# A change to a kernel

A Trainium2 kernel in raw Bass. Each change is traced through the code before it is run; then its result is given, and at the end why.

## The inputs

From the reference program:

~~~python
D_MODEL = 1024
BATCH = 1
SEQ = 1024
DEPTH = 2
DEC_BATCH = 8
DEC_SEQ = 1
PAST_LEN = 4096
PAGE_SIZE = 128
HEAD_DIM = 64
ROT_DIM = HEAD_DIM // 4
ROPE_THETA = 500000.0
DILATED_GROUPS = ((128, 1), (512, 4), (2048, 16))
N_GROUPS_A = len(DILATED_GROUPS)
N_HEADS_A = D_MODEL // HEAD_DIM
N_HEADS_B = D_MODEL // HEAD_DIM
N_KV_HEADS_B = 2
GQA_B = N_HEADS_B // N_KV_HEADS_B
WINDOW_B = 128
BLOCK_B = 128
D_FF = 2816
CONV_W = 3
N_MIXERS = 2
N_LAYERS_A = (DEPTH + 1) // 2
N_LAYERS_B = DEPTH // 2
ALPHA = (2.0 * DEPTH) ** 0.25
BETA = (8.0 * DEPTH) ** -0.25
LN_EPS = 1e-5
NEG_INF = -1e30
SCALE = 1.0 / math.sqrt(HEAD_DIM)
kernel_name = "hybrid_dilated_swa_sink_convffn_step"
~~~

The reference program's inputs, by name, type and shape:

~~~text
x_prompt: float32 [1, 1024, 1024]
x_sample: float32 [8, 1, 1024]
cache_a1: float32 [1, 8, 2, 128, 16, 64]
cache_a2: float32 [1, 8, 2, 512, 16, 64]
cache_a3: float32 [1, 8, 2, 2048, 16, 64]
cache_b: float32 [1, 8, 2, 128, 2, 64]
state_ffn: float32 [2, 8, 2, 2816]
w_qkv_a: float32 [1, 1024, 9216]
w_o_a: float32 [1, 1024, 1024]
w_qkv_b: float32 [1, 1024, 1280]
b_qkv_b: float32 [1, 1280]
sinks_b: float32 [1, 16]
w_o_b: float32 [1, 1024, 1024]
b_o_b: float32 [1, 1024]
w_up: float32 [2, 1024, 5632]
conv_w: float32 [2, 3, 2816]
conv_b: float32 [2, 2816]
w_down: float32 [2, 2816, 1024]
ln_g: float32 [2, 2, 1024]
ln_b: float32 [2, 2, 1024]
~~~

## The kernel

This version passes the check below. Parts that the changes do not touch are left out, as marked.

~~~python
import math
from contextlib import ExitStack
import numpy as np
import concourse.bass as bass
from concourse import mybir
F32 = mybir.dt.float32
F32R = mybir.dt.float32r
ALU = mybir.AluOpType
ACT = mybir.ActivationFunctionType
AX_X = mybir.AxisListType.X
P = 128
D = 1024
SEQ = 1024
NS = 8
T = SEQ + NS
PAST = 4096
HD = 64
# ... lines 18 to 21 left out
NG = len(GROUPS)
# ... lines 23 to 31 left out
KT = D // P
PAIRS = NH // 2
QT = SEQ // P
# ... lines 35 to 37 left out
CW = 352
KEYS = 128
def f32(ap):
    return ap.bitcast(F32)
def need(eng, sem, count):
    if isinstance(count, int) and count <= 0:
        return
    eng.wait_ge(sem, count)
# ... lines 46 to 55 left out
def take(ap, i):
    if isinstance(i, int):
        return ap[i]
    flat = ap[bass.ds(i, 1)]
# ... lines 60 to 63 left out
    pe.matmul(out, w_hi, x_hi, start=first, stop=False)
    pe.matmul(out, w_hi, x_lo, start=False, stop=False)
    return pe.matmul(out, w_lo, x_hi, start=False, stop=last)
# ... lines 67 to 91 left out
def pair_tokens(ap, g, s):
    if g == 0:
        return ap[:, 2 * P * s:2 * P * (s + 1)].rearrange("p (i q) -> p i q", i=2)
    if g == 1:
        return class_major(ap, g)[:, s, :].rearrange("p (i q) -> p i q", i=2)
# ... lines 97 to 103 stand in the diff
        def sb(name, shape, dt=F32):
            return ctx.enter_context(nc.sbuf_tensor("a_" + name, shape, dt))
        def ps(name):
# ... lines 107 to 114 stand in the diff
        mask = sb("mask", [P, 2 * P])
        mask3 = sb("mask3", [P, P])
        ident = sb("ident", [P, P])
        ev = sb("ev", [P, 2, CW])
        rot = sb("rot", [P, CW])
# ... lines 120 to 126 stand in the diff
        sr = sb("sr", [16, 2, NG, P])
        mt = sb("mt", [16, P])
# ... lines 129 to 135 left out
        with ExitStack() as lent:
            def sb_lent(name, shape, dt=F32R):
                return lent.enter_context(nc.sbuf_tensor("a_" + name, shape, dt))
            w_hi = sb_lent("w_hi", [P, 2, KT, P])
            w_lo = sb_lent("w_lo", [P, 2, KT, P])
# ... lines 141 to 151 left out
        s_const, s_xhi, s_xlo, s_sel, s_zero = (sem(x) for x in ("const", "xhi", "xlo", "selr", "zero"))
        x_in = [sem(f"x_in{i}") for i in range(KT)]
        w_in = [sem("w_in0"), sem("w_in1")]
        s_whi, s_wlo, s_gemm, s_evac = (sem(x) for x in ("whi", "wlo", "gemm", "evac"))
        s_shuf, s_t1, s_t2, s_qp, s_kq = (sem(x) for x in ("shuf", "t1", "t2", "qp", "kq"))
        kq_out = [sem("kq_out0"), sem("kq_out1")]
        s_vout, s_vtr, s_vev = (sem(x) for x in ("vout", "vtr", "vev"))
        s_scores, s_masked, s_probs, s_ptr, s_pt, s_pv, s_oev = (
            sem(x) for x in ("scores", "masked", "probs", "ptr", "pt", "pv", "oev"))
# ... lines 161 to 166 stand in the diff
            sem("d_" + x) for x in ("min", "exp", "step", "norm", "tr", "pts", "dn", "fin", "pn", "om", "ot"))
        k_unit = units_kv[:, 8]
        ring = [units_kv[:, k] for k in (9, 10, 11, 12)] + [raw[:, 0]]
        ring += [units_kv[:, k] for k in (0, 2, 4, 5, 1, 3, 8, 6, 7)]
        ring += [x.rearrange("p (a f) -> p a f", a=KT) for x in (
# ... lines 172 to 177 stand in the diff
        vs = flat[:, 0:192].rearrange("p (g m s) -> p g m s", g=NG, m=PAIRS)
        sel_h, sel_b, nmx, den = rot[:, 0:128], rot[:, 128:132], rot[:, 132:134], rot[:, 134:136]
        own = rot[:, 136:168].rearrange("p (m s) -> p m s", m=PAIRS)
# ... lines 181 to 188 left out
        dn = vt[:, 776:968].rearrange("p (h g m s) -> p h g m s", h=2, g=NG, m=PAIRS)
# ... lines 190 to 196 stand in the diff
        kc = KEYS + 1
        key_cols = pv_bank[:, 2 * P:4 * P].rearrange("p (h k) -> p h k", h=2)
        own_cols = gb[1][:, 0:2 * NG].rearrange("p (h g) -> p h g", h=2)
        units = [(g, b) for half in range(2) for g in range(NG) for b in range(4 * half, 4 * half + 4)]
# ... lines 201 to 206 stand in the diff
        def attends(u):
# ... lines 208 to 235 left out
        def fetch_stats(queue, q, arrived, *which):
            need(queue, s_stout, q * 16)
            for w in which:
                src = dram["st_scr"][w * 48:(w + 1) * 48, :].rearrange("(g h j) i -> g (h j i)", g=NG, h=2)
                queue.dma_start(sr[:, w, 0, :], src[0].rearrange("(r i) -> r i", i=P)).then_inc(arrived, 16)
                for h in range(2):
                    row = src[1, h * SEQ:(h + 1) * SEQ].rearrange("(c b j i) -> b j c i", c=4, b=2, i=32)
                    for b in range(2):
                        queue.dma_start(
                            sr[8 * h + 4 * b:8 * h + 4 * b + 4, w, 1, :].rearrange("j (c i) -> j c i", c=4),
                            row[b]).then_inc(arrived, 16)
                    row = src[2, h * SEQ:(h + 1) * SEQ].rearrange("(c j i) -> j c i", c=16, i=8)
                    queue.dma_start(sr[8 * h:8 * h + 8, w, 2, :].rearrange("j (c i) -> j c i", c=16),
                                   row).then_inc(arrived, 16)
# ... lines 250 to 256 stand in the diff
        def _(sp_e):
            def load_block(b):
                need(sp_e, s_wlo, b - 1)
                sp_e.dma_start(raw[:, b % 2], dram["w_a"][b].rearrange("p (k c) -> p k c", k=KT)).then_inc(w_in[b % 2], 16)
# ... lines 261 to 267 left out
            for dst, name in ((cos, "cos"), (sin, "sin"), (mask, "mask_a"), (mask3, "mask_c"), (ident, "ident")):
                sp_e.dma_start(dst[:, :], dram[name]).then_inc(s_const, 16)
# ... lines 270 to 279 left out
            def load_value(i):
# ... lines 281 to 298 left out
                    sp_e.wait_ge(s_ptr, 2 * (NU + i - 16))
# ... lines 300 to 306 stand in the diff
                if r < 3:
# ... lines 308 to 310 left out
            def body(u, i, s):
                q, g = pair_group(i)
                if attends(u):
                    roll(u)
                    if s == 0:
                        need(sp_e, s_evac, 9 * (i + 1))
                        sp_e.dma_start(dram["vT"][g][q * P:(q + 1) * P, :], vt[:, :]).then_inc(s_vout, 16)
# ... lines 318 to 340 left out
            sp_e.wait_ge(s_wlo, NB)
            sp_e.dma_start(diag, dram["diag0"]).then_inc(s_ddiag, 16)
            for k in (11, 14, 12, 13):
                load_value(k)
# ... lines 345 to 355 stand in the diff
        @block.scalar
        def _(act):
            def split_w(b):
                act.wait_ge(w_in[b % 2], 16 * (b // 2 + 1))
                need(act, s_gemm, 3 * (b - 1))
                act.copy(w_hi[:, b % 2], raw[:, b % 2]).then_inc(s_whi, 1)
            split_w(0)
            for i in range(KT):
                act.wait_ge(x_in[i], 16)
                act.copy(x_hi[:, i, :], o[:, (i % 6) // NG, i % NG, :]).then_inc(s_xhi, 1)
# ... lines 366 to 387 left out
            def evacuate_o(u):
# ... lines 389 to 394 left out
                src = pv_bank[:, 0:2 * P].rearrange("p (i q) -> p i q", i=2)
# ... lines 396 to 733 left out
        def _(pe):
# ... lines 735 to 766 left out
            def scores(u):
# ... lines 768 to 773 left out
                for j in range(2):
                    t, w0 = 2 * s + j, first_key(u, j)
                    for h in range(2):
                        rows = slice(HD * h, HD * h + HD)
# ... lines 778 to 780 left out
            def weigh_values(u):
# ... lines 782 to 786 left out
                for j in range(2):
                    need(pe, s_pt, 2 * u + j + 1)
                    b0 = first_key(u, j) // P
                    for b in range(b0, 2):
                        kt = 2 * s + j - 1 + b
                        for h in range(2):
                            c, rows = (2 * b + h) * P, slice(HD * h, HD * h + HD)
# ... lines 794 to 886 left out
            def value_four(n, x):
                half, g = divmod(n, NG)
# ... lines 889 to 901 stand in the diff
                    last.then_inc(s_val, 1)
            def spread_own():
                pe.wait_ge(s_dn, 1)
                pe.wait_ge(s_pt, 2 * NU)
                for half in range(2):
                    for g in range(NG):
                        dst = pt_bank[1][:, g * PAIRS * NS:(g + 1) * PAIRS * NS].rearrange("p (m s) -> p m s", s=NS)
                        last = pe.matmul(dst[:, :, 4 * half:4 * half + 4], sel_h, dn[:, half, g], start=True, stop=True)
                last.then_inc(s_dfin, 1)
            def gather_heads(half, part):
                pe.wait_ge(s_dom, half + 1)
                dst = pv_bank[:, 0:PAIRS * NS].rearrange("p (m s) -> p m s", s=NS)
# ... lines 914 to 938 left out
RING = 3
# ... lines 940 to 962 left out
def norm_block(stage, what, at):
# ... lines 964 to 966 left out
    if stage == 0:
        return end + 2 + at + (1 if what == "var" else 0)
    if what == "affine":
        at += 0.5
    return (26, 66)[stage - 1] + int(2 * at) if stage < NCH else end + 2 + int(2 * at)
def norm_steps(b):
    for stage in range(N_STAGES - 1):
# ... lines 974 to 993 stand in the diff
            return ctx.enter_context(nc.sbuf_tensor(f"t{layer}_" + name, shape, dt))
        def sem(name):
            return semaphore(nc, f"t{layer}_" + name, sems)
        g_bank, u_bank, z_bank, mean_bank, var_bank = banks[0:2], banks[2:4], banks[4:6], banks[6], banks[7]
        biased = layer == 1
# ... lines 999 to 1010 stand in the diff
        gtail = sb("gtail", [P, FT, 2 + NS])
        state = sb("state", [P, FT, 2, NS])
# ... lines 1013 to 1025 stand in the diff
        s_mean, s_zc, s_sq, s_red, s_var, s_sd, s_rstd, s_norm, s_xhi, s_y, s_yodd, s_ln, s_out = (
            sem(x) for x in ("mean", "zc", "sq", "red", "var", "sd", "rstd", "norm", "xhi", "y", "yodd", "lnd", "out"))
        def unit(c, m):
            return FT * c + m
# ... lines 1030 to 1038 stand in the diff
            return banks[z_index(kind, c, m) % 6] if kind == "o" else z_bank[m % 2]
        def before_in_bank(kind, c, m):
# ... lines 1041 to 1059 left out
        def stored(stage):
            return final and stage >= NCH
        def o_part(c, q):
# ... lines 1063 to 1069 stand in the diff
        def two(ap, k, n):
            return ap[:, 2 * k:2 * k + 2, 0:n]
# ... lines 1072 to 1074 left out
        def _(sp):
            def source(kind, m, j):
# ... lines 1077 to 1080 left out
                if kind == "p":
                    return dram["w_b"][AHEAD[m]]
# ... lines 1083 to 1091 stand in the diff
            def load_w(b):
                kind, c, m, j = slots[b]
# ... lines 1094 to 1109 stand in the diff
                        sp.dma_start(dst, dram[name][layer]).then_inc(s_const, 16)
                if kind == "o" and m == 5 and c + 1 < NCH:
                    for q in range(4):
                        load_o(c + 1, q)
                if stored(stage_of("d", c - 1)) and kind == "g" and m == 14:
                    store_y = c - 1
                    off, n = CHUNKS[store_y]
                    need(sp, s_y, KT * (NCH + store_y + 1))
# ... lines 1118 to 1124 stand in the diff
                sp.dma_start(views["nsink"], dram["sinks"].partition_broadcast(P)).then_inc(s_next, 16)
            need(sp, s_save, NCH * FT)
            sp.dma_start(dram["gT"][layer], gtail[:, :, :]).then_inc(s_out, 16)
            if final:
                off, n = CHUNKS[NCH - 1]
                for k in range(KT // 2):
                    need(sp, s_y, KT * (N_STAGES - 1) + k + 1)
                    need(sp, s_yodd, k + 1)
                    sp.dma_start(two(dram["yT"].rearrange("(m p) t -> p m t", p=P)[:, :, off:off + n], k, n),
                                 two(z[(N_STAGES - 1) % 2], k, n)).then_inc(s_out, 16)
            need(sp, s_out, 16 * (1 + NCH - 1 + KT // 2 if final else 1))
            if not final:
                sp.wait_ge(s_next, 16 * 6)
        @block.scalar
# ... lines 1139 to 1150 stand in the diff
                need(act, s_blk, b)
                act.activation(out_bank("o", c, m)[:, 0:n], out_bank("o", c, m)[:, 0:n], ACT.Identity,
# ... lines 1153 to 1157 left out
            def high_h(c, m):
                n = CHUNKS[c][1]
                act.wait_ge(s_mul, unit(c, m) + 1)
                act.copy(hidden(h_hi, m, n), acc[:, unit(c, m) % 3, 0:n]).then_inc(s_hhi, 1)
# ... lines 1162 to 1235 left out
                norm(N_STAGES - 1, what, k)
# ... lines 1237 to 1243 stand in the diff
                pool.wait_ge(s_whi, b + 1 - ready)
                pool.tensor_tensor(w_lo[:, b % RING, cols], raw[:, b % RING, cols],
                                   f32(w_hi[:, b % RING, cols]), ALU.subtract).then_inc(s_wlo[0], 1)
# ... lines 1247 to 1258 left out
            def low_h(c, m):
                n = CHUNKS[c][1]
                pool.wait_ge(s_hhi, unit(c, m) + 1)
                pool.tensor_tensor(hidden(h_lo, m, n), acc[:, unit(c, m) % 3, 0:n], f32(hidden(h_hi, m, n)),
                                   ALU.subtract).then_inc(s_hlo, 1)
            def norm(stage, what, k):
                n, zp, part = CHUNKS[stage % NCH][1], stage % 2, stage // NCH
                if what == "affine" and stored(stage) and stage == N_STAGES - 1:
                    m = 2 * k + 1
                    pool.wait_ge(s_norm, 4 * stage + k + 1)
                    pool.tensor_scalar(z[zp][:, m, 0:n], z[zp][:, m, 0:n], ln[:, part, 0, m:m + 1],
                                       ln[:, part, 1, m:m + 1], ALU.mult, ALU.add).then_inc(s_yodd, 1)
                if what == "affine" and not stored(stage):
                    for m in (2 * k, 2 * k + 1):
# ... lines 1273 to 1280 stand in the diff
                    low_h(c, m - 2)
                if kind == "d" and m == 0 and j == 0:
                    low_h(c, FT - 2)
                if b % 2 == 0 and ready <= b + 2 < N_BLOCKS:
                    split(b + 2)
# ... lines 1286 to 1289 left out
                if kind == "g":
                    if c == 0 and m == 0:
                        pool.wait_ge(s_set, 1)
# ... lines 1293 to 1315 left out
        def _(dve):
            def split(b):
# ... lines 1318 to 1324 stand in the diff
                dve.tensor_tensor(lo, src, f32(hi), ALU.subtract).then_inc(s_olo, 1)
            def residual(kind, c, m):
                zi, (off, n) = z_index(kind, c, m), CHUNKS[c]
                stage = stage_of(kind, c)
                dst = z[stage % 2][:, m, 0:n]
# ... lines 1330 to 1349 left out
            def convolve(c, m):
# ... lines 1351 to 1357 left out
                if c == NCH - 1:
                    ins = dve.scalar_tensor_tensor(out=acc[:, unit(c, m) % 3, k:n], in0=gbuf[:, mp, 2 + k:2 + n], scalar=tap(m, 2),
                                                   in1=state[:, m, 0, :], op0=ALU.mult, op1=ALU.add)
                chain(c, m, 0, ins)
                ins = dve.scalar_tensor_tensor(out=a, in0=gbuf[:, mp, 1:1 + k], scalar=tap(m, 1), in1=a,
# ... lines 1363 to 1414 left out
            def sample_rows():
                taps_of = lambda i: taps[:, :, i].unsqueeze(2).broadcast_to((P, FT, NS))
                old, new = state[:, :, 0, :], state[:, :, 1, :]
                dve.tensor_tensor(old, old, taps_of(0), ALU.mult).then_inc(s_rows, 1)
                dve.wait_ge(s_rows, 1)
                dve.tensor_tensor(old, old, taps_of(3), ALU.add)
                dve.tensor_tensor(new, new, taps_of(1), ALU.mult).then_inc(s_rows, 1)
                dve.wait_ge(s_rows, 2)
# ... lines 1423 to 1428 stand in the diff
            for b in range(n_blocks):
                kind, c, m, j = slots[b]
                if b % 2 == 1 and ready <= b + 2 < n_blocks:
                    split(b + 2)
# ... lines 1433 to 1454 left out
        def _(pe):
            def keep_busy(n):
# ... lines 1457 to 1463 stand in the diff
                if kind == "o":
                    if m == 0 and c > 0:
                        pe.wait_ge(s_olo, 4 * (c - staged) + 4)
                    need(pe, s_z, before_in_bank(kind, c, m) + 1)
                    return out_bank(kind, c, m), h_hi[c % 2][:, 0:KT, 0:n], h_lo[c % 2][:, 0:KT, 0:n]
# ... lines 1469 to 1486 left out
                return z_bank[m % 2], h_hi[part][:, a:a + nk, 0:n], h_lo[part][:, a:a + nk, 0:n]
            def multiply(b):
                kind, c, m, j = slots[b]
# ... lines 1490 to 1495 stand in the diff
                        pe.wait_ge(s_olo, kt // 2 + 1)
                    cols = slice(kt * P, (kt + 1) * P)
                    last = product(pe, out[:, 0:n], w_hi[:, wp, cols], w_lo[:, wp, cols], xh[:, kt], xl[:, kt],
                                   first and kt == 0, last_block and kt == nk - 1)
                last.then_inc(s_blk, 1)
            def project_ahead(b):
                i, wp = slots[b][2], b % RING
                pe.wait_ge(s_wlo[b % 2], lowered(b))
                for c in range(2):
# ... lines 1505 to 1507 left out
                    for kt in range(KT):
                        cols = slice(kt * P, (kt + 1) * P)
# ... lines 1510 to 1516 left out
            def norm(stage, what):
                n = CHUNKS[stage % NCH][1]
                if what == "mean":
                    if stage == 0:
# ... lines 1521 to 1531 stand in the diff
                multiply(b)
            for b in range(N_BLOCKS, n_blocks):
                project_ahead(b)
# ... lines 1535 to 1541 stand in the diff
        def sb(name, shape, dt=F32):
            return ctx.enter_context(nc.sbuf_tensor("b_" + name, shape, dt))
# ... lines 1544 to 1550 stand in the diff
        o_hi, o_lo = o_first
        k_hi = sb("k_hi", [P, SEQ], F32R)
        k_lo = sb("k_lo", [P, SEQ], F32R)
        q_hi = sb("q_hi", [P, 3, SEQ], F32R)
        q_lo = sb("q_lo", [P, 3, SEQ], F32R)
        v = sb("v", [P, QT, NKV_B, HD])
        ev = sb("ev", [P, 2, CW])
# ... lines 1558 to 1565 stand in the diff
        ts = sb("ts", [P, 3, 2, 2])
# ... lines 1567 to 1570 left out
        vb = raw[:, 2, :].rearrange("p (b f) -> p b f", b=NS)
# ... lines 1572 to 1579 stand in the diff
        pn, ot2 = (t2[:, a:a + PAIRS * NS].rearrange("p (m s) -> p m s", m=PAIRS) for a in (0, PAIRS * NS))
# ... lines 1581 to 1584 left out
        kd = raw[:, 0, :].rearrange("p (b k) -> p b k", b=NS)
        flat_ev = ev[:, :, :].rearrange("p a b -> p (a b)")
        om, pts = (flat_ev[:, a:a + 2 * P].rearrange("p (h c) -> p h c", h=2) for a in (0, 2 * P))
        kc = KEYS + 1
        gb = banks[6:8]
        gemm_bank = gb[0]
        s_bank, pt_bank, v_bank = banks[0:2], banks[2:4], banks[4:6]
        s_prep, s_vt = sem("prep"), sem("vt")
        w_in = [sem("w_in0"), sem("w_in1")]
        s_whi, s_wlo, s_gemm, s_evac = (sem(x) for x in ("whi", "wlo", "gemm", "evac"))
# ... lines 1595 to 1613 left out
        HELD = (0, 2, 1, 3)
# ... lines 1615 to 1656 left out
        def _(sp_e):
# ... lines 1658 to 1664 left out
            def store_o(n):
                need(sp_e, s_oev, PER * (n + 1))
                sp_e.dma_start(dram["o_scr"][n * P:(n + 1) * P, CW:SEQ], o[:, n % 2, :]
                               ).then_inc(o_out[n % 2] if n < PAIRS - 2 else s_stored, 16)
            def prepare(b):
                need(sp_e, s_wlo, NBLK - 4 if b == RING - 1 else NBLK - 3 + RING - 1 - b)
                sp_e.dma_start(raw[:, 1], dram["w_o1"][b]).then_inc(w_in[1], 16)
            load(3)
            load(4)
# ... lines 1674 to 1681 stand in the diff
                store(r)
            sp_e.wait_ge(s_vout, 16)
            sp_e.dma_start(vs[:, :], dram["vT_b"][:, SEQ:T]).then_inc(s_dvs, 16)
            def cached_keys():
                sp_e.wait_ge(s_wlo, NBLK - 3)
# ... lines 1687 to 1705 left out
        def _(act):
            def split(b):
                act.wait_ge(w_in[slot(b)], 16 * ((b - 3) // 2 + 1))
                act.wait_ge(s_gemm, b - 1 if b < 5 else 3 * (b - 3))
                act.copy(w_hi[:, slot(b)], raw[:, slot(b)]).then_inc(s_whi, 1)
# ... lines 1711 to 1714 left out
            def evacuate_v(ch):
# ... lines 1716 to 1718 left out
                src = (v_bank + gb)[ch]
                act.activation(vt[:, off:off + width], src[:, 0:width], ACT.Identity, bias=bias[:, AHEAD[V]:AHEAD[V] + 1]).then_inc(s_vt, 1)
            def evacuate(r):
                off, width, n = tokens(r)
                b = WEIGHTS[TURNS[r][0]]
                src = banks[HELD[r]] if r < 4 else gb[(r - 3) % 2]
# ... lines 1725 to 1729 left out
            def high(r):
# ... lines 1731 to 1734 left out
                elif n < width:
                    m = pair_of(r)
                    act.wait_ge(s_dz, 2)
                    for h in range(2):
                        rows = slice(HD * h, HD * h + HD)
# ... lines 1740 to 1747 left out
            def evacuate_o(s):
                n, j = divmod(s, PER)
                need(act, s_pv, 2 * s + 2)
                src, a, b = weighed(s), 2 * j * P, 2 * (j + 1) * P
# ... lines 1752 to 1818 left out
            def split(b):
                need(pool, s_whi, b - 2)
                need(pool, s_wlo, b - 3)
                pool.tensor_tensor(w_lo[:, slot(b)], raw[:, slot(b)], f32(w_hi[:, slot(b)]), ALU.subtract).then_inc(s_wlo, 1)
# ... lines 1823 to 1868 left out
        def _(dve):
            swap = [i ^ (ROT // 2) if i < ROT else i for i in range(32)]
            def split(b):
                need(dve, s_whi, b - 2)
                dve.tensor_tensor(w_lo[:, slot(b)], raw[:, slot(b)], f32(w_hi[:, slot(b)]), ALU.subtract).then_inc(s_wlo, 1)
# ... lines 1874 to 1944 left out
            def normalise():
# ... lines 1946 to 1950 left out
                for half in range(2):
                    last = dve.tensor_scalar(probs[:, half, :], probs[:, half, :], dden[:, half:half + 1], None, ALU.mult)
                last.then_inc(s_dnorm, 1)
                dve.wait_ge(s_dnorm, 1)
                for half in range(2):
                    last = dve.tensor_scalar(dn[:, half], own[:, :, :], probs[:, half, KEYS:kc], None, ALU.mult)
                last.then_inc(s_dn, 1)
# ... lines 1958 to 1964 stand in the diff
                    last = dve.tensor_reduce(om2[:, half, :], om[:, half].rearrange("p (k d) -> p d k", k=NKV_B), op=ALU.add,
# ... lines 1966 to 1971 left out
            def finish_samples():
                dve.wait_ge(s_dfin, 1)
                src = gemm_bank[:, PAIRS * NS:2 * PAIRS * NS].rearrange("p (m s) -> p m s", s=NS)
                dve.tensor_tensor(ot[:, :, :], src, ot2, ALU.add).then_inc(s_dot, 1)
# ... lines 1976 to 1997 left out
        def _(pe):
            def chunk(c):
# ... lines 2000 to 2007 left out
                for kt in range(KT):
                    cols = slice(kt * P, (kt + 1) * P)
# ... lines 2010 to 2012 left out
            def part(n, j):
                for k in range(PART * j, PART * (j + 1)):
# ... lines 2015 to 2020 left out
                    cols = slice(kt * P, (kt + 1) * P)
# ... lines 2022 to 2026 left out
            def scores(s):
# ... lines 2028 to 2032 left out
                for i in range(2):
                    t, w0 = 2 * j + i, first_key(s, i)
                    for h in range(2):
                        rows = slice(64 * h, 64 * h + 64)
# ... lines 2037 to 2084 left out
            def value_products():
                pe.wait_ge(s_dpts, 1)
                pe.wait_ge(s_dn, 1)
                for half in range(2):
                    for j in range(4):
                        rows = slice(32 * j, 32 * j + 32)
                        pe.matmul(gemm_bank[rows, 2 * P + half * P:3 * P + half * P], pts[:, half, rows], vb[:, 4 * half + j, :],
# ... lines 2092 to 2098 stand in the diff
                dst = gemm_bank[:, PAIRS * NS:2 * PAIRS * NS].rearrange("p (m s) -> p m s", s=NS)
                for half in range(2):
                    for x in range(2):
                        rows = slice(HD * x, HD * x + HD)
                        last = pe.matmul(dst[rows, :, 4 * half:4 * half + 4], om2[:, half, :], own_x[:, x], start=True, stop=True)
# ... lines 2104 to 2130 left out
def roll_pieces(dram, it):
    pieces = []
    for g, rows in ((2, 8), (1, 1), (0, 1), (3, 1)):
        src, dst = (dram["cache_b"], dram["roll_b"]) if g == 3 else (dram[f"cache{g}"], dram[f"roll{g}"])
# ... lines 2135 to 2147 left out
ROLLS = 4 * (4 * (8 + 3)) + 2
# ... lines 2149 to 2166 stand in the diff
            sp.wait_ge(s_roll, 16 * ROLLS)
def shape_constants():
    f = np.float32
    pos = np.concatenate([np.arange(SEQ), np.full(NS, PAST)]).astype(f)
# ... lines 2171 to 2174 left out
    half = ROT // 2
# ... lines 2176 to 2198 left out
    own = lambda want: ((b4[:, None, None] == seqs) & want & real[:, None, None]).astype(f)
# ... lines 2200 to 2232 left out
    for layer, w_o in enumerate((w_o_a[0], w_o_b)):
# ... lines 2234 to 2249 left out
def kernel(**inputs):
# ... lines 2251 to 2254 left out
    dram = {k: nc.dram_tensor(k, v.shape, F32, kind="ExternalInput").ap() for k, v in ins.items()}
    dram.update({k: nc.dram_tensor(k, s, F32, kind="ExternalOutput").ap() for k, s in OUTPUTS.items()})
    dram.update({k: nc.dram_tensor(k, s, F32, kind="Internal").ap() for k, s in SCRATCH.items()})
# ... lines 2258 to 2275 left out
~~~

## The check

Each version is built for the chip and then run in the instruction-level simulator with its race detector on. The run must end, and the outputs must be finite and agree with the reference within bounds. A version can fail by a data race, a semaphore race, a deadlock, NaN or inf, wrong values, a read of memory that it has not written, or a refusal by the build. The simulator fills memory that was never written with NaN and refuses most reads of bytes that still belong to an earlier tile.

## Change 1, to the kernel above

~~~diff
--- before.py
+++ after.py
@@ -97,7 +97,15 @@
     return class_major(ap, g)[:, 4 * s:4 * s + 4, :].rearrange("p (i c) q -> p i c q", i=2)
 def pair_shape(ap, g):
     return ap.rearrange("p i (c q) -> p i c q", c=2) if g == 2 else ap
-def mixer_a(nc, x_hi, x_lo, dram, s_roll):
+FIRST_AT = (T, T + CW, T + 2 * CW, T + 3 * CW, T + 4 * CW, 4 * T, 0, 3 * T)
+def first_rows(rows, p, n):
+    if n == 1:
+        return rows[:, FIRST_AT[p]:FIRST_AT[p] + CW].unsqueeze(1)
+    step = FIRST_AT[p + 1] - FIRST_AT[p]
+    return rows[:, FIRST_AT[p]:FIRST_AT[p] + 2 * step].rearrange("p (a b) -> p a b", a=2)[:, :, 0:CW]
+def samples_out(rows):
+    return rows[:, 2 * KT * CW:2 * KT * CW + PAIRS * NS].rearrange("p (m s) -> p m s", m=PAIRS)
+def mixer_a(nc, x_hi, x_lo, raw_ring, rows, dram, s_roll, s_stored):
     ctx = ExitStack()
     sems = []
     with ctx:
@@ -107,8 +115,8 @@
             return ctx.enter_context(nc.psum_tensor("a_" + name, [P, 512], F32))
         def sem(name):
             return semaphore(nc, "a_" + name, sems)
-        raw = sb("raw", [P, 2, KT, P])
-        v = sb("v", [P, QT, P])
+        raw = raw_ring[:, 0:2].rearrange("p a (k c) -> p a k c", k=KT)
+        v = raw_ring[:, 2].rearrange("p (t f) -> p t f", t=QT)
         vt = sb("vt", [P, T])
         cos = sb("cos", [P, T])
         sin = sb("sin", [P, T])
@@ -120,7 +128,7 @@
         qp = sb("qp", [P, 2, CW])
         sp = sb("sp", [P, 2, 2, 2, 2 * P])
         pt = sb("pt", [P, 2, 4 * P])
-        o = sb("o", [P, 2, NG, T])
+        o = rows[:, :].rearrange("p (a g t) -> p a g t", a=2, g=NG)
         fbm = sb("fbm", [P, NG, P])
         st = sb("st", [P, 2, 96])
         stT = sb("stT", [96, P])
@@ -161,6 +169,7 @@
         s_sttr, s_stcp, s_stout, s_srin, s_dve, s_dd, s_mw, s_f, s_fb, s_fbm, s_fbr, s_oout = (
             sem(x) for x in ("sttr", "stcp", "stout", "srin", "dve", "dd", "mw", "f", "fb", "fbm", "fbr", "oout"))
         s_rep, s_lst, s_lcp = (sem(x) for x in ("replicas", "last_stats", "last_copied"))
+        s_rows = sem("rows_in")
         s_dcon, s_dvs, s_ddiag, s_qz, s_gz, s_qbd, s_key, s_val, s_kadd, s_ownk, s_own = (
             sem("d_" + x) for x in ("con", "vs", "diag", "qz", "gz", "qbd", "key", "val", "kadd", "ownk", "own"))
         s_dmin, s_dexp, s_dstep, s_dnorm, s_dtr, s_dpts, s_dn, s_dfin, s_dpn, s_dom, s_dot = (
@@ -172,6 +181,7 @@
             sin[:, 0:D], sp[:, 0].rearrange("p b c d -> p (b c d)"), sp[:, 1].rearrange("p b c d -> p (b c d)"),
             pt[:, :, :].rearrange("p a b -> p (a b)"))] + [v[:, :, :]]
         RD = len(ring)
+        REUSED = (0, 1, 2, 3, 5)
         d_in = [sem(f"d_unit{i}") for i in range(RD)]
         s_kin = sem("d_key_in")
         flat = ev[:, :, :].rearrange("p a b -> p (a b)")
@@ -190,7 +200,8 @@
         pts = vt[:, 0:768].rearrange("p (h g r) -> p h g r", h=2, g=NG)
         flat_qp = qp[:, :, :].rearrange("p a b -> p (a b)")
         pn = flat_qp[:, 0:192].rearrange("p (g m s) -> p g m s", g=NG, m=PAIRS)
-        ot, ot2 = (flat_qp[:, a:a + 64].rearrange("p (m s) -> p m s", m=PAIRS) for a in (192, 256))
+        ot2 = flat_qp[:, 256:320].rearrange("p (m s) -> p m s", m=PAIRS)
+        ot = samples_out(rows)
         om = cos[:, 0:D]
         diag = raw[:, 1].rearrange("p a b -> p (a b)")
         v_banks = gb, s_bank
@@ -201,6 +212,8 @@
         NI = PAIRS * NG
         NB = NI * 3
         NU = NI * SUPER
+        def unit_at(i):
+            return i if i < RD else REUSED[i - RD]
         def steps(body):
             for u in range(-SUPER, NU + 2):
                 body(u, u // SUPER, u % SUPER)
@@ -250,7 +263,8 @@
         def store_merged(queue, p, tiles=slice(0, QT)):
             cols = slice(tiles.start * P, tiles.stop * P)
             need(queue, s_fbr, 8 * p + tiles.stop)
-            queue.dma_start(dram["o_scr"][p * P:(p + 1) * P, cols], o[:, p % 2, 0, cols]).then_inc(s_oout, 16)
+            queue.dma_start(dram["o_scr"][p * P:(p + 1) * P, cols], o[:, p % 2, 0, cols]
+                            ).then_inc(s_oout if p < PAIRS - 1 else s_stored, 16)
         ctx.callback(clear, nc, sems)
         block = ctx.enter_context(nc.Block())
         @block.sync
@@ -300,7 +314,7 @@
                 elif i > 16:
                     sp_e.wait_ge(s_pv, 2 * NU)
                 src = dram[f"cache{g}"][b, 1].rearrange("(k s) f -> k s f", s=DIL[g])[:, 0, :]
-                sp_e.dma_start(ring[i % RD], src.rearrange("k (a f) -> k a f", a=KT)).then_inc(d_in[i % RD], 16)
+                sp_e.dma_start(ring[unit_at(i)], src.rearrange("k (a f) -> k a f", a=KT)).then_inc(d_in[unit_at(i)], 16)
             def store_turned(i1, r):
                 q1, g1 = pair_group(i1)
                 off, width = CHUNKS[r % 3]
@@ -345,11 +359,19 @@
             store_merged(sp_e, PAIRS - 2)
             for k in range(15, len(units)):
                 load_value(k)
+            sp_e.wait_ge(s_val, 2)
+            sp_e.dma_start(raw_ring[:, 0], dram["w_o0"][0]).then_inc(s_rows, 16)
+            sp_e.wait_ge(s_lst, 2)
+            sp_e.wait_ge(s_oout, 16 * (PAIRS - 1))
+            for p in range(6):
+                if p == 5:
+                    sp_e.wait_ge(s_fbr, 8 * (PAIRS - 1) + 3)
+                sp_e.dma_start(first_rows(rows, p, 1)[:, 0, :], dram["o_scr"][p * P:(p + 1) * P, 0:CW]).then_inc(s_rows, 16)
             for layer in range(2):
                 sp_e.dma_start(dram["roll_ffn"][layer], dram["ffn_rows"][layer, :, 1, :]).then_inc(s_roll, 16)
             sp_e.wait_ge(s_dot, 1)
-            sp_e.dma_start(dram["o_scr"].rearrange("(m p) s -> p m s", p=P)[:, :, SEQ:T], ot).then_inc(s_oout, 16)
-            sp_e.wait_ge(s_oout, 16 * (PAIRS + 2))
+            sp_e.dma_start(dram["o_scr"].rearrange("(m p) s -> p m s", p=P)[:, :, SEQ:T], ot).then_inc(s_stored, 16)
+            sp_e.wait_ge(s_rows, 16 * 7)
             sp_e.wait_ge(s_vout, 16 * NI)
             sp_e.wait_ge(kq_out[0], 32 * NI)
             sp_e.wait_ge(kq_out[1], 16 * NI)
@@ -889,13 +911,13 @@
                 for j in range(4):
                     i = 4 * n + j
                     if x == 0:
-                        pe.wait_ge(d_in[i % RD], 16 * (i // RD + 1))
+                        pe.wait_ge(d_in[unit_at(i)], 16 * (i // RD + 1))
                 pe.wait_ge(s_dpts, 2)
                 if n == NG:
                     pe.wait_ge(s_masked, 4 * NU)
                 for j in range(4):
                     rows = slice(32 * j, 32 * j + 32)
-                    rhs = ring[(4 * n + j) % RD].rearrange("p a b -> p (a b)")[:, 512 * x:512 * x + 512]
+                    rhs = ring[unit_at(4 * n + j)].rearrange("p a b -> p (a b)")[:, 512 * x:512 * x + 512]
                     last = pe.matmul(v_banks[half][x][rows, :], pts[:, half, g, rows], rhs, start=(g == 0),
                                      stop=(g == NG - 1), tile_position=(0, 32 * j))
                 if x == 1:
@@ -974,20 +996,20 @@
         for what, k, at in NORM:
             if norm_block(stage, what, at) == b:
                 yield stage, what, k
-def mixer_b_constants(zb):
+def mixer_b_constants(rows):
     views, at = {}, 0
-    flat = zb[:, :, :].rearrange("p m c -> p (m c)")
     for name, size in (("cos", T), ("sin", T), ("mask", 2 * P), ("ident", P), ("nsink", NH), ("bias", 2 + PAIRS)):
-        views[name] = flat[:, at:at + size]
+        views[name] = rows[:, at:at + size]
         at += size
     return views
-def trunk(nc, x_hi, x_lo, banks, ring, zb, o_first, s_stored, dram, layer):
+def trunk(nc, x_hi, x_lo, banks, ring, rows, o_first, s_stored, dram, layer):
     ctx = ExitStack()
     sems = []
     final = layer == 1
     slots = trunk_slots(layer)
     n_blocks = len(slots)
     ready = RING if layer == 1 else 0
+    loaded = RING if layer == 1 else 1
     staged = 1 if layer == 1 else 0
     with ctx:
         def sb(name, shape, dt=F32):
@@ -999,12 +1021,13 @@
         h_hi = (o_first[0], sb("h_hi", [P, FT - KT, CW], F32R))
         h_lo = (o_first[1], sb("h_lo", [P, FT - KT, CW], F32R))
         raw, w_hi, w_lo = ring
-        z = [zb, sb("z", [P, KT, CW])]
+        z = [rows[:, i * KT * CW:(i + 1) * KT * CW].rearrange("p (m c) -> p m c", m=KT) for i in range(2)]
+        a = 2 * KT * CW + PAIRS * NS
+        rstd, mean_w = rows[:, a:a + CW], rows[:, a + CW:a + CW + P]
         sq2 = sb("sq2", [P, 2, CW])
         sq = sb("sq", [P, 2, CW])
         sums = sb("sums", [P, CW])
         sums2 = sb("sums2", [P, 2, CW])
-        rstd = sb("rstd", [P, CW])
         gbuf = sb("gbuf", [P, 2, CW + 2])
         acc = sb("acc", [P, 3, CW])
         hist = sb("hist", [P, FT, 2])
@@ -1013,13 +1036,13 @@
         taps = sb("taps", [P, FT, 4])
         ln = sb("ln", [P, 2, 2, KT])
         bias = sb("bias", [P, KT])
-        mean_w = sb("mean_w", [P, P])
         eps = sb("eps", [P, 1])
         s_const, s_bias, s_ohi, s_olo, s_set, s_next = (sem(x) for x in ("const", "bias", "ohi", "olo", "set", "next"))
         o_in = [sem(f"o_in{i}") for i in range(4)]
         w_in = [sem(f"w_in{i}") for i in range(RING)]
         s_whi, s_blk = sem("whi"), sem("blk")
         s_wlo = [sem("wlo_pool"), sem("wlo_dve")]
+        s_first = sem("wlo_first")
         s_ze, s_zx, s_z, s_add, s_rows = (sem(x) for x in ("ze", "zx", "z", "add", "rows"))
         s_gev, s_hist, s_save, s_cv, s_conv, s_silu, s_mul, s_hhi, s_hlo = (
             sem(x) for x in ("gev", "hist", "save", "cv", "conv", "silu", "mul", "hhi", "hlo"))
@@ -1030,9 +1053,11 @@
         def hidden(parts, m, n):
             return parts[0][:, m, 0:n] if m < KT else parts[1][:, m - KT, 0:n]
         def prepared(parity):
-            return len(range(parity, ready, 2))
+            return len(range(parity, max(ready, 1), 2))
         def lowered(b):
             return b // 2 + 1 - prepared(b % 2)
+        def arrived(b):
+            return b // RING + 1 - (1 if b % RING < loaded else 0)
         def z_index(kind, c, m):
             return KT * stage_of(kind, c) + m
         def out_bank(kind, c, m):
@@ -1063,7 +1088,8 @@
             n = CHUNKS[c][1]
             stage = (h_hi, h_lo)[q // 2][1][:, KT + 2 * (q % 2):KT + 2 + 2 * (q % 2), 0:n]
             pair = slice(2 * q, 2 * q + 2)
-            return f32(stage), h_hi[c % 2][:, pair, 0:n], h_lo[c % 2][:, pair, 0:n]
+            src = f32(stage) if c > 0 else first_rows(rows, 2 * q, 2)
+            return src, h_hi[c % 2][:, pair, 0:n], h_lo[c % 2][:, pair, 0:n]
         def squared(stage, k, n):
             buf = (acc, sq2)[k - 2] if stage == N_STAGES - 1 and k > 1 else sq
             return buf[:, 0:2, 0:n]
@@ -1083,9 +1109,10 @@
                 return dram["w_down"][3 * m + j]
             def load_o(c, q):
                 off, n = CHUNKS[c]
-                need(sp, s_olo, 4 * (c - 1 - staged) + q + 1)
-                if staged and c == 1 and q == 0:
-                    sp.wait_ge(s_stored, 16 * 3)
+                if c == 1 and q == 0:
+                    sp.wait_ge(s_stored, 16 * 3 * (layer + 1))
+                if c > 1:
+                    sp.wait_ge(s_olo, 4 * (c - 1 - staged) + q + 1)
                 sp.dma_start(o_part(c, q)[0],
                              dram["o_scr"].rearrange("(m p) t -> p m t", p=P)[:, 2 * q:2 * q + 2, off:off + n]
                              ).then_inc(o_in[q], 16)
@@ -1094,16 +1121,14 @@
                 n = pieces(b) * P
                 if b >= RING:
                     need(sp, s_wlo[(b - RING) % 2], lowered(b - RING))
+                if b == RING and not staged:
+                    sp.wait_ge(s_first, 1)
                 sp.dma_start(raw[:, b % RING, 0:n], source(kind, m, j)[:, 0:n]).then_inc(w_in[b % RING], 16)
-            if not staged:
-                load_w(0)
-                for q in range(4):
-                    load_o(0, q)
             if biased:
                 sp.dma_start(bias[:, :], dram["bias_o"]).then_inc(s_bias, 16)
             for b in range(1, n_blocks):
                 kind, c, m, j = slots[b]
-                if b >= ready:
+                if b >= loaded:
                     load_w(b)
                 if b == 3:
                     for dst, name in ((state[:, :, :, :], "state"), (taps[:, :, :], "taps"), (ln[:, :, :, :], "ln")):
@@ -1118,7 +1143,7 @@
                     sp.dma_start(dram["yT"].rearrange("(m p) t -> p m t", p=P)[:, :, off:off + n],
                                  z[(NCH + store_y) % 2][:, :, 0:n]).then_inc(s_out, 16)
             if not final:
-                views = mixer_b_constants(zb)
+                views = mixer_b_constants(rows)
                 sp.wait_ge(s_blk, N_BLOCKS)
                 for part, name in (("cos", "cos"), ("sin", "sin"), ("mask", "mask_b"), ("ident", "ident"), ("bias", "bias_b")):
                     sp.dma_start(views[part], dram[name]).then_inc(s_next, 16)
@@ -1139,12 +1164,12 @@
         def _(act):
             def split(b):
                 cols = slice(0, pieces(b) * P)
-                act.wait_ge(w_in[b % RING], 16 * (b // RING + 1 - ready // RING))
+                need(act, w_in[b % RING], 16 * arrived(b))
                 need(act, s_blk, b - RING + 1)
                 act.copy(w_hi[:, b % RING, cols], raw[:, b % RING, cols]).then_inc(s_whi, 1)
             def split_o(c, q):
                 src, hi, _ = o_part(c, q)
-                act.wait_ge(o_in[q], 16 * (c + 1 - staged))
+                need(act, o_in[q], 16 * c)
                 act.copy(hi, src).then_inc(s_ohi, 1)
             def add_bias(b, c, m):
                 n = CHUNKS[c][1]
@@ -1237,7 +1262,7 @@
         @block.gpsimd
         def _(pool):
             pool.memset(hist[:, :, :], 0.0).then_inc(s_set, 1)
-            pool.memset(mean_w[:, :], 1.0 / D).then_inc(s_set, 1)
+            pool.memset(mean_w, 1.0 / D).then_inc(s_set, 1)
             pool.memset(eps[:, :], LN_EPS).then_inc(s_set, 1)
             def split(b):
                 cols = slice(0, pieces(b) * P)
@@ -1273,8 +1298,6 @@
                         pool.wait_ge(s_xhi, KT * stage + m + 1)
                         pool.tensor_scalar(z[zp][:, m, 0:n], z[zp][:, m, 0:n], ln[:, part, 0, m:m + 1],
                                            ln[:, part, 1, m:m + 1], ALU.mult, ALU.add).then_inc(s_y, 1)
-            if not ready:
-                split(0)
             for b in range(n_blocks):
                 kind, c, m, j = slots[b]
                 if kind == "g" and m > 1:
@@ -1318,7 +1341,7 @@
                 cols = slice(0, pieces(b) * P)
                 dve.wait_ge(s_whi, b + 1 - ready)
                 dve.tensor_tensor(w_lo[:, b % RING, cols], raw[:, b % RING, cols],
-                                  f32(w_hi[:, b % RING, cols]), ALU.subtract).then_inc(s_wlo[1], 1)
+                                  f32(w_hi[:, b % RING, cols]), ALU.subtract).then_inc(s_wlo[1] if b % 2 else s_first, 1)
             def split_o(c, q):
                 src, hi, lo = o_part(c, q)
                 dve.wait_ge(s_ohi, 4 * (c - staged) + q + 1)
@@ -1423,6 +1446,7 @@
                 dve.tensor_tensor(old, old, new, ALU.add).then_inc(s_rows, 1)
                 dve.wait_ge(s_rows, 3)
             if not staged:
+                split(0)
                 for q in range(4):
                     split_o(0, q)
                 split(1)
@@ -1457,7 +1481,7 @@
                 for _ in range(n):
                     pe.matmul(var_bank[:, 0:CW], x_hi[:, 0, 0:P], x_hi[:, 1, 0:CW], start=True, stop=True)
             if not staged:
-                keep_busy(30)
+                keep_busy(12)
             def operands(b):
                 kind, c, m, j = slots[b]
                 off, n = CHUNKS[c]
@@ -1490,6 +1514,8 @@
                 n, nk, wp = CHUNKS[c][1], pieces(b), b % RING
                 first, last_block = kind != "d" or j == 0, kind != "d" or j == 2
                 need(pe, s_wlo[b % 2], lowered(b))
+                if b == 0 and not staged:
+                    pe.wait_ge(s_first, 1)
                 out, xh, xl = operands(b)
                 for kt in range(nk):
                     if b == 0 and kt % 2 == 0 and not staged:
@@ -1521,11 +1547,11 @@
                         pe.wait_ge(s_set, 3)
                     pe.wait_ge(s_add, 7 * (stage + 1))
                     need(pe, s_zc, 4 * stage)
-                    pe.matmul(mean_bank[:, 0:n], mean_w[:, :], sums[:, 0:n], start=True, stop=True).then_inc(s_mean, 1)
+                    pe.matmul(mean_bank[:, 0:n], mean_w, sums[:, 0:n], start=True, stop=True).then_inc(s_mean, 1)
                 if what == "var":
                     pe.wait_ge(s_red, 4 * (stage + 1))
                     need(pe, s_sd, stage)
-                    pe.matmul(var_bank[:, 0:n], mean_w[:, :], sums2[:, 0, 0:n], start=True, stop=True).then_inc(s_var, 1)
+                    pe.matmul(var_bank[:, 0:n], mean_w, sums2[:, 0, 0:n], start=True, stop=True).then_inc(s_var, 1)
             for b in range(N_BLOCKS):
                 for stage, what, k in norm_steps(b):
                     norm(stage, what)
@@ -1535,7 +1561,7 @@
             if final:
                 for what, k in LAST:
                     norm(N_STAGES - 1, what)
-def mixer_b(nc, x_hi, x_lo, banks, ring, zb, o_first, s_stored, dram):
+def mixer_b(nc, x_hi, x_lo, banks, ring, rows, o_first, s_stored, dram):
     ctx = ExitStack()
     sems = []
     with ctx:
@@ -1544,7 +1570,7 @@
         def sem(name):
             return semaphore(nc, "b_" + name, sems)
         raw, w_hi, w_lo = ring
-        views = mixer_b_constants(zb)
+        views = mixer_b_constants(rows)
         cos, sin, mask, ident, nsink, bias = (views[name] for name in ("cos", "sin", "mask", "ident", "nsink", "bias"))
         o = sb("o", [P, 2, SEQ - CW])
         ot = sb("d_ot", [P, PAIRS, NS])
@@ -1558,8 +1584,9 @@
         rot = sb("rot", [P, CW])
         t2 = sb("t2", [P, CW])
         qp = sb("qp", [P, 2, CW])
-        sp = sb("sp", [P, 3, 2, 2, 2 * P])
-        vt = sp[:, 1:3].rearrange("p a b c d -> p (a b c d)")[:, 0:T]
+        sp_at = KT * CW
+        sp = rows[:, sp_at:sp_at + 3 * 8 * P].rearrange("p (a b c d) -> p a b c d", a=3, b=2, c=2)
+        vt = rows[:, sp_at + 8 * P:sp_at + 8 * P + T]
         pt = [sb(f"pt{i}", [P, 2, 4 * P]) for i in range(2)]
         nm0 = sb("nm0", [P, 3, 2, 2])
         nm = sb("nm", [P, 3, 2, 2])
@@ -1572,8 +1599,7 @@
         kown = sb("d_kown", [P, NS])
         vs = sb("d_vs", [P, NS])
         probs = sb("d_probs", [P, 2, KEYS + 1])
-        diag = sb("d_diag", [P, P])
-        sel_h = sb("d_sel_h", [P, P])
+        diag, sel_h = (rows[:, a:a + P] for a in (sp_at + 24 * P, sp_at + 25 * P))
         own = sb("d_own", [P, PAIRS, 4])
         own_x = sb("d_own_x", [P, 2, PAIRS, 4])
         dn = sb("d_dn", [P, 2, PAIRS, 4])
@@ -1674,8 +1700,8 @@
             store(0)
             sp_e.wait_ge(s_vt, 3)
             sp_e.dma_start(dram["vT_b"], vt).then_inc(s_vout, 16)
-            for dst, src in ((vb, dram["cache_b"][:, 1].rearrange("b k f -> k b f")), (diag[:, :], dram["diag1"]),
-                             (sel_h[:, :], dram["sel_h"]), (own[:, :, :], dram["own"]), (own_x[:, :, :, :], dram["own_x"]),
+            for dst, src in ((vb, dram["cache_b"][:, 1].rearrange("b k f -> k b f")), (diag, dram["diag1"]),
+                             (sel_h, dram["sel_h"]), (own[:, :, :], dram["own"]), (own_x[:, :, :, :], dram["own_x"]),
                              (sink[:, :], dram["sink_rows"])):
                 sp_e.dma_start(dst, src).then_inc(s_dcon, 16)
             for r in (2, 4):
@@ -1958,7 +1984,7 @@
             def own_heads():
                 dve.wait_ge(s_dval, 1)
                 for half in range(2):
-                    last = dve.tensor_tensor(om[:, half], gemm_bank[:, 2 * P + half * P:3 * P + half * P], diag[:, :], ALU.mult)
+                    last = dve.tensor_tensor(om[:, half], gemm_bank[:, 2 * P + half * P:3 * P + half * P], diag, ALU.mult)
                 dve.tensor_copy(t2[:, 0:PAIRS * NS], gemm_bank[:, 0:PAIRS * NS])
                 ordered(last)
                 for half in range(2):
@@ -2092,7 +2118,7 @@
                                   start=True, stop=True, tile_position=(0, 32 * j))
                 dst = gemm_bank[:, 0:PAIRS * NS].rearrange("p (m s) -> p m s", s=NS)
                 for half in range(2):
-                    last = pe.matmul(dst[:, :, 4 * half:4 * half + 4], sel_h[:, :], dn[:, half], start=True, stop=True)
+                    last = pe.matmul(dst[:, :, 4 * half:4 * half + 4], sel_h, dn[:, half], start=True, stop=True)
                 last.then_inc(s_dval, 1)
             def gather_heads():
                 pe.wait_ge(s_dom, 1)
@@ -2149,18 +2175,19 @@
 def build(nc, dram):
     x_hi = nc.alloc_sbuf_tensor("x_hi", [P, KT, T], F32R)
     x_lo = nc.alloc_sbuf_tensor("x_lo", [P, KT, T], F32R)
+    raw = nc.alloc_sbuf_tensor("raw", [P, RING, KT * P], F32)
+    rows = nc.alloc_sbuf_tensor("rows", [P, 2 * NG * T], F32)
     s_roll = nc.alloc_semaphore("rolled")
-    mixer_a(nc, x_hi, x_lo, dram, s_roll)
+    s_stored = nc.alloc_semaphore("stored")
+    mixer_a(nc, x_hi, x_lo, raw, rows, dram, s_roll, s_stored)
     banks = [nc.alloc_psum_tensor(f"bank{i}", [P, 512], F32) for i in range(8)]
-    ring = [nc.alloc_sbuf_tensor(name, [P, RING, KT * P], dt) for name, dt in (("raw", F32), ("w_hi", F32R), ("w_lo", F32R))]
-    zb = nc.alloc_sbuf_tensor("zb", [P, KT, CW], F32)
+    ring = [raw] + [nc.alloc_sbuf_tensor(name, [P, RING, KT * P], F32R) for name in ("w_hi", "w_lo")]
     o_first = [nc.alloc_sbuf_tensor(name, [P, KT, CW], F32R) for name in ("o_hi", "o_lo")]
-    s_stored = nc.alloc_semaphore("stored")
     for layer in range(2):
         if layer:
-            mixer_b(nc, x_hi, x_lo, banks, ring, zb, o_first, s_stored, dram)
+            mixer_b(nc, x_hi, x_lo, banks, ring, rows, o_first, s_stored, dram)
         names = {"w_o": f"w_o{layer}", "w_up": f"w_up{layer}", "w_down": f"w_down{layer}"}
-        trunk(nc, x_hi, x_lo, banks, ring, zb, o_first, s_stored, {**dram, **{k: dram[v] for k, v in names.items()}}, layer)
+        trunk(nc, x_hi, x_lo, banks, ring, rows, o_first, s_stored, {**dram, **{k: dram[v] for k, v in names.items()}}, layer)
     with nc.Block() as block:
         @block.sync
         def _(sp):
~~~

### Trace

**Step 1. Hunks in order.**
- Helpers `FIRST_AT`, `first_rows`, `samples_out`; `mixer_a` gains `raw_ring`, `rows`, `s_stored`.
- `raw`, `v` become views of `raw_ring`; `o` a view of `rows`.
- New `s_rows`, `REUSED`, `unit_at`; `ot` moves from `flat_qp` to `rows`.
- Pair 7 stores and the sample store count on `s_stored`; SP preloads `w_o0[0]` and six row pieces; the final `s_oout` wait goes.
- Trunk: `z`, `rstd`, `mean_w` in `rows`; `s_first`, `loaded`, `arrived`; split 0 moves from Pool to DVE; chunk 0 of `o` is read from `rows`; `keep_busy(12)`.
- `mixer_b`: constants, `sp`, `vt`, `diag`, `sel_h` in `rows`.
- `build`: allocations moved.

**Step 2. Shapes and offsets.** `rows` has 6T = 6192 columns. `FIRST_AT` = 1032, 1384, 1736, 2088, 2440, 4128, 0, 3096. For n=2: q=0 has step 352, range 1032..1736. q=2 has step 1688, range 2440..5816. q=3 has step 3096, range 0..6192 exactly. All divide in two and stay in bounds. Samples take 5632..5696, `rstd` 5696..6048, `mean_w` 6048..6176. In `mixer_b`, constants end at 1032+1032+256+128+16+10 = 2474, below `sp_at` = 2816; `sp` ends at 5888, `diag` at 6016, `sel_h` at 6144. The samples, `rstd` and `mean_w` do not overlap one another, nor do `mixer_b`'s constants, `sp`, `diag` and `sel_h`.

**Step 3. Do the chunk-0 rows hold the right data?** `o[:, p % 2, 0]` starts at 0 for pair 6 and 3T for pair 7. These are the source of `store_merged`, so columns 0:352 are what `o_scr` would return. Pairs 0 to 5 are read back from `o_scr` after `sp_e.wait_ge(s_oout, 16 * (PAIRS - 1))`. The old total `PAIRS + 2` is 10: seven earlier pairs, one sample store, hence two pieces for pair 7. So `s_oout` reaches exactly 112, a full count as the Trainium skill's DMA page demands.

**Step 4. Do those loads overwrite something still needed?** Pairs 0 to 4 land in 1032..2792, groups 1 and 2 of parity 0, last read when pair 6 is merged. `store_merged(sp_e, PAIRS - 2)` already waited for `s_fbr` 56. Pair 5 lands in 4128..4480, group 1 of pair 7, tokens 0 to 351, tiles 0 to 2. `s_fbr >= 59` means three tiles of pair 7 merged, 384 tokens. Covered, provided tiles count in order, which `8 * p + tiles.stop` already assumes.

**Step 5. `ot` in `rows`.** Columns 5632..5696 are 5T+472..5T+536: pair 7, group 2, tokens of tiles 3 and 4. Can the write of `ot` come before the merge reads them? That write and the merge of pair 7 are in left-out lines. It remains open; no printed line shows a conflict.

**Step 6. Ring reuse.** The ring counts 4+1+9+4+1 = 19. Units 19 to 23 go to slots 0, 1, 2, 3, 5. Unit 4 in `raw[:, 0]` is read in n=1, and `s_val` increments once per n, so `wait_ge(s_val, 2)` precedes the `w_o0` load. Slot 5 (unit 5) is also read in n=1, so unit 23 needs the same stage as old slot 4 did. The wait inside `load_value` is left out. `d_in[5]` must reach 16*(23//19+1) = 32 and receives two DMAs. Consistent.

**Step 7. Does SP block itself?** After unit 23 it needs `s_val` 2, `s_lst` 2, `s_oout` 112, `s_fbr` 59. The later printed SP work is rolls and the sample store, on which none of these depends in the printed lines. No cycle appears.

**Step 8. In-flight stores crossing into trunk 0.** Pair 7 (3096 onward) and samples may still be read by DMA. Stage 0 writes `z[0]`, 0..2816, and `rstd` from 5696: disjoint. `z[1]` (2816..5632) is first written in stage 1, from "o" chunk 1, whose load follows `sp.wait_ge(s_stored, 16 * 3 * (layer + 1))`. Increments are 2+1 = 3 in layer 0. In layer 1 `store_o` adds two for n ≥ 6; the sample store would be the third, matching the old constant 16*3. The sum 96 fits. Nothing writes 5632..5696 until `mixer_b`.

**Step 9. Does stage 0 overwrite rows before they are split?** `z[0][:, 0]` at 0..352 covers pair 6, but block 0's product passes `s_olo` 1, 2, 3, 4 at kt 0, 2, 4, 6, after DVE has read all four q. The residual follows that product. Closed by `pe.wait_ge(s_olo, kt // 2 + 1)`.

**Step 10. Staging waits.** Chunk 1 drops its `s_olo` wait; in layer 0 chunk 0 no longer uses the stage buffers, so no earlier reader exists there. Chunk 2 waits 4*(1-staged)+q+1: 5..8 in layer 0, 1..4 in layer 1. `o_in[q]` receives 16 for chunk 1, 32 for chunk 2; ACT needs 16*c. Agreement.

**Step 11. Weight counts, layer 0.** `arrived(0)` = 0, `arrived(1)` = 1, `arrived(3)` = 1; `load_w(3)` is the first increment of `w_in[0]`. `prepared(0)` = 1, so `lowered(0)` = 0, `lowered(2)` = 1; Pool's first split is now block 2, making `s_wlo[0]` 1. Block 0 is signalled by DVE on `s_first`; PE waits for it at b=0 and SP at b=RING before overwriting `raw[:, 0]`. DVE's loop splits only odd blocks, so `s_first` stays 1. Layer 1: `prepared` is 2 and 1 as before, and `arrived` is b//3 as before.

**Step 12. First reads.** ACT's `split(0)` has no wait, but its bytes were fenced by `sp_e.wait_ge(s_rows, 16 * 7)` (one weight, six rows) before the block ended. `mean_w` is memset by Pool in each layer, with `s_set` 3 before use; this matters because `sel_h` (6016..6144) overwrites it.

**Step 13. Space.** Trunk: `x` 66048, ring 36864, `o_first` 22528, `rows` 24768, tails 39424, others (`sq2` through `eps`) 19892; total 209524 bytes against about 208 KiB. It fits. `mixer_a` is unchanged (raw+v = 12 KiB). `mixer_b` grows from 11264+12288+1024 to 24768, 192 bytes; its printed tensors come to about 211 KB, with a few small ones left out, so the total cannot be closed.

**Step 14. Names.** `rows = slice(...)` appears inside nested functions such as `scores` and `value_products`, none of which needs the outer tensor. `raw[:, 1].rearrange` and `mean_w` work as access patterns.

**Step 15. Weighing.** No printed line yields a fault; the counts agree. The riskiest new access is pair 7's unfinished store beside `z[1]`, closed by the `s_stored` wait. Left open are `ot` over pair 7's group 2, which would be a data race, and the last kilobyte of `mixer_b`. The forecast is a pass.

Verdict before the run: it passes the check (chance of passing: 77 in 100).

### Result

The version passed the check. It also gave the right result on a Trainium2 chip.

## Why change 1 passed

A near version failed with a semaphore race:

~~~text
SemaphoreRace: Pool (I-18141) increments semaphore 117:t0_wlo_pool from 1 to 2 and is not ordered after SP (I-16252)'s wait for it >= 1, which can be met by DVE (I-19100) (incremented it to 1) and also by this update: on hardware the wait may pass after either.
~~~

From that version to this one:

~~~diff
--- before.py
+++ after.py
@@ -1043,4 +1043,5 @@
         s_whi, s_blk = sem("whi"), sem("blk")
         s_wlo = [sem("wlo_pool"), sem("wlo_dve")]
+        s_first = sem("wlo_first")
         s_ze, s_zx, s_z, s_add, s_rows = (sem(x) for x in ("ze", "zx", "z", "add", "rows"))
         s_gev, s_hist, s_save, s_cv, s_conv, s_silu, s_mul, s_hhi, s_hlo = (
@@ -1053,5 +1054,5 @@
             return parts[0][:, m, 0:n] if m < KT else parts[1][:, m - KT, 0:n]
         def prepared(parity):
-            return len(range(parity, ready, 2))
+            return len(range(parity, max(ready, 1), 2))
         def lowered(b):
             return b // 2 + 1 - prepared(b % 2)
@@ -1121,4 +1122,6 @@
                 if b >= RING:
                     need(sp, s_wlo[(b - RING) % 2], lowered(b - RING))
+                if b == RING and not staged:
+                    sp.wait_ge(s_first, 1)
                 sp.dma_start(raw[:, b % RING, 0:n], source(kind, m, j)[:, 0:n]).then_inc(w_in[b % RING], 16)
             if biased:
@@ -1339,5 +1342,5 @@
                 dve.wait_ge(s_whi, b + 1 - ready)
                 dve.tensor_tensor(w_lo[:, b % RING, cols], raw[:, b % RING, cols],
-                                  f32(w_hi[:, b % RING, cols]), ALU.subtract).then_inc(s_wlo[b % 2], 1)
+                                  f32(w_hi[:, b % RING, cols]), ALU.subtract).then_inc(s_wlo[1] if b % 2 else s_first, 1)
             def split_o(c, q):
                 src, hi, lo = o_part(c, q)
@@ -1512,4 +1515,6 @@
                 first, last_block = kind != "d" or j == 0, kind != "d" or j == 2
                 need(pe, s_wlo[b % 2], lowered(b))
+                if b == 0 and not staged:
+                    pe.wait_ge(s_first, 1)
                 out, xh, xl = operands(b)
                 for kt in range(nk):
~~~

The easiest place to break is block 0's low half, which moves from Pool's `split(0)` to DVE in layer 0 while Pool still lowers blocks 2, 4 and on. In the near version DVE signalled through `s_wlo[b % 2]`, so two engines raised `t0_wlo_pool`. `prepared(0)` was 0 there, so `lowered(0)` was 1. SP's wait for it >= 1 is likely the one in `load_w(3)`, ahead of the DMA that overwrites `raw[:, 0]`.

The message names DVE's increment to 1 and Pool's from 1 to 2, and says either can meet that wait. Pool's block 2 could therefore release SP before DVE had read block 0's raw weights. The rule, that an increment a wait does not count but that can also meet it must be ordered after the wait or after the increments it counts, fits the message.

Here `then_inc(s_wlo[1] if b % 2 else s_first, 1)` gives DVE's even split its own semaphore, leaving `s_wlo[0]` to Pool alone. `max(ready, 1)` makes `lowered(0)` 0 and `lowered(2)` 1, matching Pool's first increment. SP waits on `s_first` at `b == RING`, and PE waits on it at block 0, so both former users of that signal follow DVE. Layer 1 keeps `prepared` at 2 and 1, and does no block-0 split in its trunk.

The trace in hindsight. The forecast was right. Step 11 decided it: it recounts `lowered`, finds `s_first` raised once by DVE, and names both its waiters. It argues by counts and does not say that an increment of `s_wlo[0]` which a wait does not count must be ordered after that wait or after the increments it counts, the point the near version broke.

The sums 209524, 192 and 19 recount.

The pass settles, for the check, step 5's doubt (`ot` over pair 7's group 2, whose ordering lines are left out) and step 13's space doubt in `mixer_b`. Steps 6 and 7 also leaned on left-out waits in `load_value` and elsewhere, step 3 inferred pair 7's two stores from an old total, and step 8 used them and inferred layer 1's third increment the same way. The chip's right result is one reported observation, not proof of every ordering.

To carry over. When one item of work moves to another engine, check which engines increment the semaphore it signals: a matching total is not enough if another engine's later increment can meet the same wait. If it gets a semaphore of its own, shift the old counts and give every former waiter the new wait.
